# PSUM placement and ordering of the four latent-query tiles at the end of the MLA prologue

A Trainium2 kernel in raw Bass, reviewed for correctness before it was run.

## The reference

~~~python
import jax, jax.numpy as jnp
from jax import lax
import numpy as np
D_MODEL = 2048
BATCH = 1
SEQ = 256
DEPTH = 2
GRID_W = 64
CTX_LEN = 256
N_MIXERS = 2
MIXER_MLA = 0
MIXER_FOURIER = 1
N_MLA_LAYERS = (DEPTH + 1) // 2
N_FNO_LAYERS = DEPTH // 2
N_HEADS = 16
Q_LORA = 512
KV_LORA = 512
QK_NOPE = 128
QK_ROPE = 64
V_DIM = 128
ROPE_BASE = 10000.0
Q_BLOCK = 128
SM_SCALE = (QK_NOPE + QK_ROPE) ** -0.5
FNO_GROUPS = 8
FNO_GROUP_DIM = D_MODEL // FNO_GROUPS
D_FF = 5632
CONV_W = 3
NORM_EPS = 1e-6
N_MOD = 6
kernel_name = "hybrid_mla_fnet_convffn_dit"
def _rmsnorm(x, g):
    xf = x.astype(jnp.float32)
    y = xf * lax.rsqrt(jnp.mean(xf * xf, axis=-1, keepdims=True) + NORM_EPS)
    return (y * g.astype(jnp.float32)).astype(x.dtype)
def _ada(cond, w, b):
    m = jax.nn.silu(cond) @ w + b
    m = m.reshape(m.shape[:-1] + (N_MOD, D_MODEL))
    return jnp.split(m, N_MOD, axis=-2)
def _modulate(h, shift, scale):
    return h * (1 + scale) + shift
def _axial_rope_tables(n, dtype):
    rows = n // GRID_W
    r, col = jnp.meshgrid(jnp.arange(rows, dtype=jnp.float32),
                          jnp.arange(GRID_W, dtype=jnp.float32), indexing="ij")
    r = r.reshape(-1)
    col = col.reshape(-1)
    half = QK_ROPE // 2
    inv_freq = jnp.power(ROPE_BASE, -jnp.arange(0, half, 2, dtype=jnp.float32) / half)
    ang_r = r[:, None] * inv_freq
    ang_c = col[:, None] * inv_freq
    ang = jnp.concatenate([ang_r, ang_r, ang_c, ang_c], axis=-1)
    return jnp.cos(ang).astype(dtype), jnp.sin(ang).astype(dtype)
def _rotate_axial(u):
    half = QK_ROPE // 2
    q = half // 2
    a1, a2 = u[..., :q], u[..., q:half]
    b1, b2 = u[..., half:half + q], u[..., half + q:]
    return jnp.concatenate([-a2, a1, -b2, b1], axis=-1)
def _apply_rope(u, cos, sin):
    return u * cos + _rotate_axial(u) * sin
def _mla_down(h, w_dqkv):
    d = h @ w_dqkv
    return d[..., :Q_LORA], d[..., Q_LORA:Q_LORA + KV_LORA], d[..., Q_LORA + KV_LORA:]
def _mla_queries(c_q, g_q, w_uq):
    b, n, _ = c_q.shape
    q = (_rmsnorm(c_q, g_q) @ w_uq).reshape(b, n, N_HEADS, QK_NOPE + QK_ROPE)
    return q[..., :QK_NOPE], q[..., QK_NOPE:]
def _mla_keys(c_kv, g_kv, w_ukv):
    b, n, _ = c_kv.shape
    kv = (_rmsnorm(c_kv, g_kv) @ w_ukv).reshape(b, n, N_HEADS, QK_NOPE + V_DIM)
    return kv[..., :QK_NOPE], kv[..., QK_NOPE:]
def _attend(qn, qr, kn, kr, v):
    s = jnp.einsum("bqhd,bkhd->bhqk", qn, kn) + jnp.einsum("bqhr,bkr->bhqk", qr, kr)
    p = jax.nn.softmax(s.astype(jnp.float32) * SM_SCALE, axis=-1).astype(v.dtype)
    return jnp.einsum("bhqk,bkhd->bqhd", p, v)
def _mla(hx, hc, w_dqkv, g_q, g_kv, w_uq, w_ukv, w_o, cos, sin, ctx_out):
    b, n, _ = hx.shape
    cq_x, ckv_x, kr_x = _mla_down(hx, w_dqkv)
    qn_x, qr_x = _mla_queries(cq_x, g_q, w_uq)
    qr_x = _apply_rope(qr_x, cos[None, :, None, :], sin[None, :, None, :])
    kn_x, v_x = _mla_keys(ckv_x, g_kv, w_ukv)
    kr_x = _apply_rope(kr_x, cos[None], sin[None])
    cq_c, ckv_c, kr_c = _mla_down(hc, w_dqkv)
    kn_c, v_c = _mla_keys(ckv_c, g_kv, w_ukv)
    kn = jnp.concatenate([kn_c, kn_x], axis=1)
    kr = jnp.concatenate([kr_c, kr_x], axis=1)
    v = jnp.concatenate([v_c, v_x], axis=1)
    nb = n // Q_BLOCK
    def to_blocks(t):
        return jnp.moveaxis(t.reshape((b, nb, Q_BLOCK) + t.shape[2:]), 1, 0)
    def block(qs):
        qn_b, qr_b = qs
        return _attend(qn_b, qr_b, kn, kr, v)
    o = lax.map(block, (to_blocks(qn_x), to_blocks(qr_x)))
    o = jnp.moveaxis(o, 0, 1).reshape(b, n, N_HEADS * V_DIM)
    yx = o @ w_o
    yc = None
    if ctx_out:
        qn_c, qr_c = _mla_queries(cq_c, g_q, w_uq)
        oc = _attend(qn_c, qr_c, kn_c, kr_c, v_c)
        yc = oc.reshape(b, hc.shape[1], N_HEADS * V_DIM) @ w_o
    return yx, yc
def _fourier_mix(h, w):
    b, n, _ = h.shape
    hg = h.astype(jnp.float32).reshape(b, n, FNO_GROUPS, FNO_GROUP_DIM)
    f = jnp.fft.fft2(hg, axes=(1, 3), norm="ortho").real
    return f.reshape(b, n, D_MODEL).astype(h.dtype) @ w
def _dwconv3(u, w, bias):
    up = jnp.pad(u, ((0, 0), (1, 1), (0, 0)))
    return up[:, :-2] * w[0] + up[:, 1:-1] * w[1] + up[:, 2:] * w[2] + bias
def _conv_ffn(h, w_up, conv_w, conv_b, w_down):
    u = _dwconv3(h @ w_up, conv_w, conv_b)
    val, gate = jnp.split(u, 2, axis=-1)
    return (val * jax.nn.silu(gate)) @ w_down
def setup_inputs(seed: int = 0) -> dict:
    key = jax.random.key(seed)
    ks = jax.random.split(key, 20)
    nrm = jax.random.normal
    f32 = jnp.float32
    D = D_MODEL
    return {
        "x": nrm(ks[0], (BATCH, SEQ, D), f32),
        "c": nrm(ks[1], (BATCH, D), f32),
        "ctx": nrm(ks[2], (BATCH, CTX_LEN, D), f32),
        "c_ctx": nrm(ks[3], (D,), f32),
        "ada_w": nrm(ks[4], (DEPTH, D, N_MOD * D), f32) * D ** -0.5,
        "ada_b": nrm(ks[5], (DEPTH, N_MOD * D), f32) * 0.02,
        "norm1_g": 1.0 + 0.02 * nrm(ks[6], (DEPTH, D), f32),
        "norm2_g": 1.0 + 0.02 * nrm(ks[7], (DEPTH, D), f32),
        "mla_w_dqkv": nrm(ks[8], (N_MLA_LAYERS, D, Q_LORA + KV_LORA + QK_ROPE), f32) * D ** -0.5,
        "mla_q_norm_g": 1.0 + 0.02 * nrm(ks[9], (N_MLA_LAYERS, Q_LORA), f32),
        "mla_kv_norm_g": 1.0 + 0.02 * nrm(ks[10], (N_MLA_LAYERS, KV_LORA), f32),
        "mla_w_uq": nrm(ks[11], (N_MLA_LAYERS, Q_LORA, N_HEADS * (QK_NOPE + QK_ROPE)), f32) * Q_LORA ** -0.5,
        "mla_w_ukv": nrm(ks[12], (N_MLA_LAYERS, KV_LORA, N_HEADS * (QK_NOPE + V_DIM)), f32) * KV_LORA ** -0.5,
        "mla_w_o": nrm(ks[13], (N_MLA_LAYERS, N_HEADS * V_DIM, D), f32) * (N_HEADS * V_DIM) ** -0.5,
        "fno_w": nrm(ks[14], (N_FNO_LAYERS, D, D), f32) * D ** -0.5,
        "ffn_w_up": nrm(ks[15], (DEPTH, D, 2 * D_FF), f32) * D ** -0.5,
        "ffn_conv_w": nrm(ks[16], (DEPTH, CONV_W, 2 * D_FF), f32) * CONV_W ** -0.5,
        "ffn_conv_b": nrm(ks[17], (DEPTH, 2 * D_FF), f32) * 0.02,
        "ffn_w_down": nrm(ks[18], (DEPTH, D_FF, D), f32) * D_FF ** -0.5,
        "final_norm_g": 1.0 + 0.02 * nrm(ks[19], (D,), f32),
    }
def reference(x, c, ctx, c_ctx, ada_w, ada_b, norm1_g, norm2_g, mla_w_dqkv, mla_q_norm_g,
              mla_kv_norm_g, mla_w_uq, mla_w_ukv, mla_w_o, fno_w, ffn_w_up, ffn_conv_w,
              ffn_conv_b, ffn_w_down, final_norm_g):
    n = x.shape[1]
    cos, sin = _axial_rope_tables(n, x.dtype)
    for i in range(DEPTH):
        kind = i % N_MIXERS
        j = i // N_MIXERS
        ctx_later = any(l % N_MIXERS == MIXER_MLA for l in range(i + 1, DEPTH))
        sh1, sc1, g1, sh2, sc2, g2 = _ada(c, ada_w[i], ada_b[i])
        hx = _modulate(_rmsnorm(x, norm1_g[i]), sh1, sc1)
        hc = None
        if kind == MIXER_MLA or ctx_later:
            csh1, csc1, cg1, csh2, csc2, cg2 = _ada(c_ctx, ada_w[i], ada_b[i])
            hc = _modulate(_rmsnorm(ctx, norm1_g[i]), csh1, csc1)
        if kind == MIXER_MLA:
            yx, yc = _mla(hx, hc, mla_w_dqkv[j], mla_q_norm_g[j], mla_kv_norm_g[j], mla_w_uq[j],
                          mla_w_ukv[j], mla_w_o[j], cos, sin, ctx_later)
        else:
            yx = _fourier_mix(hx, fno_w[j])
            yc = _fourier_mix(hc, fno_w[j]) if ctx_later else None
        x = x + g1 * yx
        x = x + g2 * _conv_ffn(_modulate(_rmsnorm(x, norm2_g[i]), sh2, sc2),
                               ffn_w_up[i], ffn_conv_w[i], ffn_conv_b[i], ffn_w_down[i])
        if ctx_later:
            ctx = ctx + cg1 * yc
            ctx = ctx + cg2 * _conv_ffn(_modulate(_rmsnorm(ctx, norm2_g[i]), csh2, csc2),
                                        ffn_w_up[i], ffn_conv_w[i], ffn_conv_b[i], ffn_w_down[i])
    return _rmsnorm(x, final_norm_g)
_drawn_inputs = setup_inputs
def setup_inputs(seed=0):
    import zlib
    import numpy as np
    out = dict(_drawn_inputs(seed))
    spreads = {}
    factors = {'norm1_g': 6.941,
     'norm2_g': 2.841,
     'mla_q_norm_g': 8.0,
     'mla_kv_norm_g': 8.0,
     'ffn_conv_b': 3.589,
     'final_norm_g': 2.922}
    for name, (base, spread) in spreads.items():
        noise = np.random.default_rng([zlib.crc32(name.encode()), seed]).standard_normal(out[name].shape)
        drawn = base * np.exp(spread * noise) if base else spread * noise
        out[name] = __import__('jax').numpy.asarray(drawn.astype(out[name].dtype))
    for name, factor in factors.items():
        out[name] = (out[name] * factor).astype(out[name].dtype)
    return out
~~~

## The kernel before

This version failed with a data race:

~~~text
PsumBankConflict: PSUM bank conflict (core 0): Activation READ(bank5) and the earlier PE WRITE(bank5) both use PSUM bank 5, partitions 0-31, and nothing orders them: the earlier instruction is PE instruction #968 and engine Activation is only synchronized with PE instructions through #949. Two engines may not access one 2048-byte PSUM bank within the same 32-partition quadrant at the same time, reads included and whether or not their bytes overlap (here partitions 0-127 on PE and 0-127 on Activation): the bank is one single-ported RAM per partition and the hardware does not arbitrate. On trn2 the NEFF runs to completion and NRT reports TRAINIUM_NC_ERROR_TYPE_PSUM_COLLISION (NRT_EXEC_COMPLETED_WITH_ERR, code 1004), a colliding read can return corrupted data and a colliding Activation or DVE write is mostly dropped; measured for every pairing of a PE write, an Activation read or write and a DVE read or write in one block, clean across quadrants and across banks. Order the two with a semaphore wait, or put them on different banks. (neuron-cc's scheduler fences such pairs, in a pass concourse does not run; Tile serializes the accesses to each PSUM bank.)
Prior Instruction I-7813 :  PE Matmult out=[dt.float32@bank5_set+256:[[512, 128], [1, 256]]] in=[dt.float32r@h_hi_50_set+1536:[[4096, 128], [1, 256]], dt.float32r@w_hi_56_set+768:[[4096, 128], [1, 128]]] start_tensor_calc=False stop_tensor_calc=False tile_size=(128, 128) tile_position=(0, 0) 
[cut]
~~~

Parts that the change does not touch are left out, as marked.

~~~python
from contextlib import ExitStack
import numpy as np
import concourse.bass as bass
from concourse import mybir
P = 128
D = 2048
KT = D // P
SEQ = 256
NTOK = 2 * SEQ
HEADS = 16
LORA = 512
LT = LORA // P
ROPE = 64
VD = 128
SM_SCALE = (128 + ROPE) ** -0.5
EPS = 1e-6
D_FF = 5632
FT = D_FF // P
PARTS = (32, 12)
UNIT = P
CH = 8 * UNIT
RING = 4
EARLY_RING = 2 * RING
GRID_W = 64
QUARTERS = 4
QK = KT // QUARTERS
MODS_EARLY = 2 * QUARTERS
def prologue():
# ... lines 29 to 34 left out
    plan += [("kr", 0, 0), ("kr", 0, 1), ("ckv", QUARTERS - 1, 0), ("ckv", QUARTERS - 1, 1)]
    return plan + [("cq", t, e) for t in range(LT) for e in range(2)]
PLAN = prologue()
C_OF = {step: c for c, step in enumerate(PLAN)}
N_PRO = len(PLAN)
C_RAW = N_PRO - 2
C_HEAD = N_PRO
N_HEAD = 2 * HEADS
C_WO = C_HEAD + N_HEAD
C_FFN0 = C_WO + 2 * KT
N_FFN = FT * 4 + FT * KT // 8
C_FNO = C_FFN0 + N_FFN
C_FFN1 = C_FNO + 2 * KT
N_CHUNKS = C_FFN1 + N_FFN
SH1, SC1, G1, SH2, SC2, G2 = range(6)
ADA_BLOCKS = [(G1, 1), (SC2, 1), (SH2, 1), (G2, 2), (6 + SC1, 2), (6 + SH2, 1), (6 + SC2, 1), (6 + G2, 1)]
B_DQKV, B_HEADS, B_WO, B_UP0, B_DOWN0, B_PART0, B_FNO, B_UP1 = range(8)
ADA_AT = [0]
for _first, _n in ADA_BLOCKS:
    ADA_AT.append(ADA_AT[-1] + 32 * _n)
N_ADA = ADA_AT[-1]
def backbone(nc, xT, ctxT, cond, ada_late, ada_b, gains, lat_gains, weights, conv, consts, rope,
             dft, outT):
    f32, f32r = mybir.dt.float32, mybir.dt.float32r
    ALU, ACT, AX = mybir.AluOpType, mybir.ActivationFunctionType, mybir.AxisListType
    es = ExitStack()
    with es:
        base = -(-nc.sbuf_base // 64) * 64
        room = nc.sbuf_usable_end - base
        es.enter_context(nc.sbuf_tensor("arena", [P, (room - 64) // 4], f32))
        cursor = [0]
        def at(name, shape, dtype, offset):
            return nc.alloc_sbuf_tensor_at(name, shape, dtype, offset=base + offset)
        def place(name, shape, dtype=f32):
            offset = cursor[0]
            cursor[0] += -(-4 * int(np.prod(shape[1:])) // 32) * 32
            assert cursor[0] <= room - 64, (name, cursor[0], room)
            return at(name, shape, dtype, offset)
        x = place("x", [P, KT, SEQ])
        h_hi = place("h_hi", [P, KT, SEQ], f32r)
# ... lines 75 to 84 left out
        rs_at = cursor[0]
        rstd = place("rstd", [P, NTOK])
        sq = place("sq", [P, NTOK])
        sqt_at = cursor[0]
        sqt = place("sqt", [P, 2, SEQ])
        cq_sq = at("cq_sq", [P, LT, SEQ], f32, rs_at + 4 * NTOK)
        conv_at = cursor[0]
        conv_s = place("conv_s", [P, 2 * FT, 4])
# ... lines 93 to 107 left out
        ident, ones = const_s[:, 0, :], const_s[:, 1, :]
        phase_at = cursor[0]
        ckv_hi = place("ckv_hi", [P, LT, NTOK], f32r)
        o = cursor[0]
        ckv_lo = place("ckv_lo", [P, LT, NTOK], f32r)
        ckv = at("ckv", [P, LT, NTOK], f32, o)
        cq_hi = place("cq_hi", [P, LT, SEQ], f32r)
        o = cursor[0]
        cq_lo = place("cq_lo", [P, LT, SEQ], f32r)
        cq = at("cq", [P, LT, SEQ], f32, o)
        kr_hi = place("kr_hi", [P, 2, NTOK], f32r)
        kr_lo = place("kr_lo", [P, 2, NTOK], f32r)
        heads_at = cursor[0]
        qn_hi = place("qn_hi", [P, 2, SEQ], f32r)
        qn_lo = place("qn_lo", [P, 2, SEQ], f32r)
        kn_hi = place("kn_hi", [P, 2, NTOK], f32r)
        kn_lo = place("kn_lo", [P, 2, NTOK], f32r)
        v_hi = place("v_hi", [P, 2, 4, 2 * VD], f32r)
        v_lo = place("v_lo", [P, 2, 4, 2 * VD], f32r)
        qr_hi = place("qr_hi", [P, 2, SEQ], f32r)
        qr_lo = place("qr_lo", [P, 2, SEQ], f32r)
        pt_at = cursor[0]
        pt_hi = place("pt_hi", [P, 4, SEQ], f32r)
        pt_lo = place("pt_lo", [P, 4, SEQ], f32r)
        rope_s = place("rope_s", [P, 2 * SEQ + P + 2])
        cos, sin, rot = rope_s[:, 0:SEQ], rope_s[:, SEQ:2 * SEQ], rope_s[:, 2 * SEQ:2 * SEQ + P]
        pairing = rope_s[0:4, 2 * SEQ + P:]
        early_rows = at("early_rows", [P, QUARTERS, CH], f32, phase_at)
        hc_hi = at("hc_hi", [P, KT, SEQ], f32r, heads_at)
        ctx_sq = at("ctx_sq", [P, KT, SEQ], f32, heads_at)
        hc_lo = at("hc_lo", [P, KT, SEQ], f32r, heads_at + 4 * KT * SEQ)
        ctx_s = at("ctx_s", [P, KT, SEQ], f32, heads_at + 4 * KT * SEQ)
        kro = at("kro", [P, NTOK], f32, pt_at + 2048)
        krt = at("krt", [P, SEQ], f32, pt_at + 4096)
        assert heads_at + 8 * KT * SEQ <= pt_at + 2048
        prob = at("prob", [P, 2, NTOK], f32, rs_at)
        qraw = at("qraw", [P, SEQ], f32, sqt_at)
        tq = at("tq", [P, SEQ], f32, sqt_at + 4 * SEQ)
        diag = at("diag", [P, 2, P], f32, conv_at)
        cursor[0] = phase_at
        a_hi = place("a_hi", [P, PARTS[0], SEQ], f32r)
        a_lo = place("a_lo", [P, PARTS[0], SEQ], f32r)
        cv = place("cv", [P, 2, 2, SEQ])
        ga = at("ga", [P, SEQ], f32, rs_at + 12 * SEQ)
        acc1 = place("acc1", [P, D])
        cursor[0] = phase_at
        ab_hi = place("ab_hi", [P, 2, 2, 2 * SEQ], f32r)
        cursor[0] = phase_at + 4 * PARTS[1] * SEQ
        dft_hi = place("dft_hi", [P, 2, 3 * SEQ], f32r)
        o = cursor[0]
        dft_lo = place("dft_lo", [P, 2, 3 * SEQ], f32r)
        dft_s = at("dft_s", [P, 2, 3 * SEQ], f32, o)
        assert cursor[0] <= phase_at + 4 * PARTS[0] * SEQ
        ab_lo = place("ab_lo", [P, 2, 2, 2 * SEQ], f32r)
        f_hi = place("f_hi", [P, KT, SEQ], f32r)
        f_lo = place("f_lo", [P, KT, SEQ], f32r)
        bank = [es.enter_context(nc.psum_tensor(f"bank{i}", [P, 512], f32)) for i in range(8)]
        sem = lambda name: es.enter_context(nc.semaphore(name))
        raw_in = [sem(f"raw_in{s}") for s in range(RING)]
        ada_in = [sem(f"ada_in{s}") for s in range(RING)]
        early_in = [sem(f"early_in{s}") for s in range(EARLY_RING)]
        cond_in, x_in, ctx_in, const_in, small_in, conv_in, dft_in = (
            sem(n) for n in ("cond_in", "x_in", "ctx_in", "const_in", "small_in", "conv_in", "dft_in"))
        stored = sem("stored")
        hi_done, lo_done, chunk_used = sem("hi_done"), sem("lo_done"), sem("chunk_used")
        silu_c_done, silu_split, ada_used = sem("silu_c_done"), sem("silu_split"), sem("ada_used")
        rows_out, rows_turned = sem("rows_out"), sem("rows_turned")
        acc_cleared, ada_summed, mod_done, scl_done = (
            sem("acc_cleared"), sem("ada_summed"), sem("mod_done"), sem("scl_done"))
        sq_done, sqt_done, norm_summed, var_done, std_done, rstd_done = (
            sem(n) for n in ("sq_done", "sqt_done", "norm_summed", "var_done", "std_done", "rstd_done"))
        sq0_done, lat_sq = sem("sq0_done"), sem("lat_sq")
        pre_done, h_hi_done, h_ready = sem("pre_done"), sem("h_hi_done"), sem("h_ready")
        lat_pre, lat_hi, lat_ready = sem("lat_pre"), sem("lat_hi"), sem("lat_ready")
        kr_taken, kr_rot, kr_step, kr_hi_done, kr_ready, kr_zero = (
            sem("kr_taken"), sem("kr_rot"), sem("kr_step"), sem("kr_hi_done"), sem("kr_ready"), sem("kr_zero"))
        tile_done, tile_taken, y_done, y_free = sem("tile_done"), sem("tile_taken"), sem("y_done"), sem("y_free")
        proj_done, proj_taken, kq_hi, v_hi_done, rope_step, qr_hi_done, qr_ready = (
            sem(n) for n in ("proj_done", "proj_taken", "kq_hi", "v_hi_done", "rope_step", "qr_hi_done", "qr_ready"))
        s_done, mx_done, negmax_done, exp_done, rinv_done, diag_done = (
            sem(n) for n in ("s_done", "mx_done", "negmax_done", "exp_done", "rinv_done", "diag_done"))
        t_done, pt_hi_done, pt_ready, o_done, o_hi_done, o_taken = (
            sem(n) for n in ("t_done", "pt_hi_done", "pt_ready", "o_done", "o_hi_done", "o_taken"))
        mid_done, left_done, silu_done, gated, a_hi_done, a_ready = (
            sem(n) for n in ("mid_done", "left_done", "silu_done", "gated", "a_hi_done", "a_ready"))
        dft_hi_done, dft_ready, ab_done, ab_hi_done, ab_ready, f_hi_done = (
            sem(n) for n in ("dft_hi_done", "dft_ready", "ab_done", "ab_hi_done", "ab_ready", "f_hi_done"))
        T_UP0, T_DFT = 4, 4 + 2 * FT
        T_UP1 = T_DFT + KT
        Y_WO, Y_FFN0 = 0, KT
        Y_FNO, Y_FFN1 = Y_FFN0 + 2 * KT, Y_FFN0 + 3 * KT
        NRM_KV, NRM_Q, NRM_L0F, NRM_L1, NRM_L1F, NRM_OUT = 2, 3, 4, 5, 6, 7
        H_L0F, H_L1, H_L1F, H_OUT = 32, 48, 64, 80
        SQ_ADDS = KT - 1
        FOURIER_AT = (5, 9, 13)
        MOD_G2 = (MODS_EARLY + 4, MODS_EARLY + 8)
        def one(ap):
            return ap.rearrange("p o n -> p (o n)")
        def row(t, i):
            return one(t[:, bass.ds(i, 1), :])
        def source(c):
            return early[:, c % EARLY_RING, :] if c < C_RAW else raw[:, c % RING, :]
        def early_bank(g, e):
            return 4 + (2 * g + e) % 3
        def cq_bank(t):
            return bank[4 + t // 2][:, (t % 2) * SEQ:(t % 2 + 1) * SEQ]
        PRE_AT = {4: (0, 1), 5: (2, 3), 6: (4,), 7: (5,), 8: (6,), 9: (7,)}
        HI_AT = {5: (0, 1), 6: (2, 3), 7: (4,), 8: (5,), 9: (6,), 10: (7,)}
        LO_AT = {5: (0,), 6: (1, 2), 7: (3,), 8: (4,), 9: (5,), 10: (6,), 11: (7,)}
        def proj_index(n):
            return 6 + 4 * n
        def proj_at(n):
            return 3 + 2 * n
        def head_chunk(n):
            return C_HEAD + 3 + 2 * n
        B_K, B_Q, B_V, B_R = 0, 1, (2, 0), 2
        block = es.enter_context(nc.Block())
        @block.sync
        def _(sp):
            def load_chunk(c, slot):
                sp.dma_start(raw[:, slot, :], one(weights[bass.ds(c, 1), :, :].rearrange("o p n -> p o n")))\
                    .then_inc(raw_in[slot], 16)
            def load_early(c):
                sp.dma_start(early[:, c % EARLY_RING, :], weights[c, :, :]).then_inc(early_in[c % EARLY_RING], 16)
            def follow_split(c, slot):
                if isinstance(c, int) and c + RING >= N_CHUNKS:
                    return
                sp.wait_ge(lo_done, c + 1)
                load_chunk(c + RING, slot)
            def follow_ada(a, slot):
                if isinstance(a, int) and a + RING >= N_ADA:
                    return
                sp.wait_ge(ada_used, a + 1)
                sp.dma_start(ada[:, slot, :], one(ada_late[bass.ds(a + RING, 1), :, :].rearrange("o p n -> p o n")))\
                    .then_inc(ada_in[slot], 16)
            sp.dma_start(cond_s[:, :, :], cond).then_inc(cond_in, 16)
            sp.dma_start(const_s[:, :, :], consts).then_inc(const_in, 16)
            for c in range(2):
                load_early(c)
            sp.dma_start(ctx_s[:, :, :], ctxT).then_inc(ctx_in, 16)
            for c in range(2, 4):
                load_early(c)
            sp.dma_start(x[:, :, :], xT).then_inc(x_in, 16)
            for c in range(4, EARLY_RING):
                load_early(c)
            sp.dma_start(gain_s[:, :, :], gains).then_inc(small_in, 16)
            sp.dma_start(lgain_s[:, :, :], lat_gains).then_inc(small_in, 16)
            sp.dma_start(bias_s[:, :, :], ada_b).then_inc(small_in, 16)
            sp.dma_start(rope_s[:, :], rope).then_inc(small_in, 16)
            for c in range(EARLY_RING, C_RAW):
                sp.wait_ge(lo_done, c - EARLY_RING + 1)
                load_early(c)
            for c in range(C_RAW, C_RAW + RING):
                sp.wait_ge(lo_done, c - EARLY_RING + 1)
                load_chunk(c, c % RING)
            for s in range(RING):
                sp.wait_ge(lo_done, C_RAW - RING + s + 1)
                sp.dma_start(ada[:, s, :], ada_late[s, :, :]).then_inc(ada_in[s], 16)
            for c in range(C_RAW, C_HEAD + 3):
                follow_split(c, c % RING)
            def heads(n0, limit):
                for s in range(4):
                    for e in range(4):
                        follow_ada(4 * (n0 + s) + e, e)
                    for e in range(2):
                        if limit is None or C_HEAD + 7 + 2 * (n0 + s) + e <= limit:
                            follow_split(C_HEAD + 7 + 2 * (n0 + s) + e, (C_HEAD + 7 + 2 * s + e) % RING)
            for n0 in range(0, HEADS, 4):
                heads(n0, C_WO + 3)
            sp.wait_ge(t_done, 2 * HEADS)
            sp.dma_start(conv_s[:, :, :], conv[0]).then_inc(conv_in, 16)
            def square(c0, b):
                with sp.Fori(0, KT // 2) as i:
                    for t in range(2):
                        for e in range(2):
                            follow_ada(ADA_AT[b] + 4 * i + 2 * t + e, 2 * t + e)
                        for e in range(2):
                            follow_split(c0 + 4 * i + 2 * t + 4 + e, (c0 + 2 * t + e) % RING)
            def ffn(c0, layer):
                def up(c, a):
                    for s in range(2):
                        if a is not None:
                            for e in range(2):
                                follow_ada(a + 2 * s + e, 2 * s + e)
                        for e in range(4):
                            follow_split(c + 4 * s + 4 + e, (c0 + e) % RING)
                if layer == 0:
                    with sp.Fori(0, 16) as i:
                        up(c0 + 8 * i, ADA_AT[B_UP0] + 4 * i)
                else:
                    with sp.Fori(0, 7) as i:
                        up(c0 + 8 * i, ADA_AT[B_UP1] + 4 * i)
                    up(c0 + 56, ADA_AT[B_UP1] + 28)
                    with sp.Fori(8, 16) as i:
                        up(c0 + 8 * i, None)
                c1 = c0 + 4 * PARTS[0]
                with sp.Fori(0, 8) as i:
                    for t in range(2):
                        if layer == 0:
                            for e in range(4):
                                follow_ada(ADA_AT[B_DOWN0] + 8 * i + 4 * t + e, e)
                        for e in range(4):
                            follow_split(c1 + 8 * i + 4 * t + 4 + e, (c1 + e) % RING)
                c2 = c1 + 2 * PARTS[0]
                with sp.Fori(0, PARTS[1] // 2) as i:
                    up(c2 + 8 * i, ADA_AT[B_PART0] + 4 * i if layer == 0 else None)
                c3 = c2 + 4 * PARTS[1]
                if layer == 0:
                    sp.wait_ge(chunk_used, c2)
                    sp.dma_start(dft_s[:, :, :], dft).then_inc(dft_in, 16)
                for t in range(8):
# ... lines 319 to 359 left out
        def _(act):
# ... lines 361 to 396 left out
            for c, (kind, g, k) in enumerate(PLAN):
                split_early(c)
                if kind == "ada" and g == 0:
                    if 3 <= k < 11:
                        piece_squares((k - 3) // 4, (k - 3) % 4)
                    if k == 14:
                        std(1, NTOK)
                if kind == "ada" and g:
                    if k == 1:
# ... lines 406 to 415 left out
                if kind == "cq" and (g, k) in ((0, 1), (1, 0)):
                    act.wait_ge(chunk_used, C_OF["ckv", QUARTERS - 1, g] + 1)
                    for t in (2 * g, 2 * g + 1):
                        act.activation(acc0[:, t * NTOK:(t + 1) * NTOK], bank[t][:, :], ACT.Square).then_inc(lat_sq, 1)
                if kind == "cq" and (g, k) == (1, 1):
                    act.wait_ge(kr_step, 3)
                    act.copy(kr_hi[0:ROPE, 0, :], kro[0:ROPE, :]).then_inc(kr_hi_done, 1)
                    act.copy(kr_hi[ROPE:P, 1, :], kro[ROPE:P, :]).then_inc(kr_hi_done, 1)
                if kind == "cq" and (g, k) == (2, 1):
                    std(2, NTOK)
            def cq_square(t):
                act.wait_ge(chunk_used, C_OF["cq", t, 1] + 1)
# ... lines 428 to 571 left out
        def _(dve):
# ... lines 573 to 633 left out
            def first_pre(g, j):
                k, context = QK * g + j // 2, j % 2 == 0
                dst, src, i, cols = (ctx_s, ctx_s, 1, slice(0, SEQ)) if context else (h_pre, x, 0, slice(SEQ, NTOK))
                dve.scalar_tensor_tensor(dst[:, k, :], src[:, k, :], scl[:, i, k:k + 1], rstd[:, cols],
                                         ALU.mult, ALU.mult).then_inc(pre_done, 1)
# ... lines 639 to 647 left out
            def kr_turn():
                dve.wait_ge(kr_rot, 1)
                dve.tensor_tensor(krt[:, :], bank[7][:, 0:SEQ], sin, ALU.mult).then_inc(kr_step, 1)
                dve.tensor_tensor(kro[:, SEQ:NTOK], kro[:, SEQ:NTOK], cos, ALU.mult).then_inc(kr_step, 1)
                dve.wait_ge(kr_step, 2)
                dve.tensor_tensor(kro[:, SEQ:NTOK], kro[:, SEQ:NTOK], krt[:, :], ALU.add).then_inc(kr_step, 1)
                dve.memset(kr_hi[ROPE:P, 0, :].bitcast(f32), 0.0).then_inc(kr_zero, 1)
                dve.memset(kr_lo[ROPE:P, 0, :].bitcast(f32), 0.0).then_inc(kr_zero, 1)
# ... lines 656 to 662 left out
            def kv_normalise():
                invert(2, NTOK)
                for m in range(LT):
                    dve.scalar_tensor_tensor(ckv[:, m, :], bank[m][:, :], lgain_s[:, 1, m:m + 1], rstd[:, :],
                                             ALU.mult, ALU.mult).then_inc(lat_pre, 1)
            for c, (kind, g, k) in enumerate(PLAN):
                split_early(c)
                if kind == "ada" and g == 0:
                    if k == 13:
                        dve.wait_ge(norm_summed, 2)
                        variance(NTOK, D)
                    if k == 15:
                        invert(1, NTOK)
                if kind == "ada" and g:
                    if k == 3:
# ... lines 678 to 696 left out
                if kind == "cq":
# ... lines 698 to 703 left out
                    if (g, k) == (2, 0):
                        dve.wait_ge(norm_summed, NRM_KV + 1)
                        variance(NTOK, LORA)
                    if (g, k) == (2, 1):
                        kv_normalise()
# ... lines 709 to 841 left out
            def ffn(c0, T0, P0, layer):
# ... lines 843 to 867 left out
                def single(b):
                    def ops(i, s):
                        for e in range(2):
                            ada_step(b, 2 * i + s, 2 * s + e, ADA_AT[b] + 4 * i + 2 * s + e)
                    return ops
                def none(i, s):
                    pass
# ... lines 875 to 962 left out
                                         ALU.mult, ALU.mult).then_inc(pre_done, 1)
        @block.tensor
        def _(pe):
            def product(out, slot, u, hi_part, lo_part, first, last):
                wh = w_hi[:, slot, u * UNIT:(u + 1) * UNIT]
                wl = w_lo[:, slot, u * UNIT:(u + 1) * UNIT]
                pe.matmul(out, wh, hi_part, start=first, stop=False)
                pe.matmul(out, wh, lo_part, start=False, stop=False)
                return pe.matmul(out, wl, hi_part, start=False, stop=last)
            def moving(out, a_h, a_l, b_h, b_l, first, last):
                pe.matmul(out, a_h, b_h, start=first, stop=False)
                pe.matmul(out, a_h, b_l, start=False, stop=False)
                return pe.matmul(out, a_l, b_h, start=False, stop=last)
            def residual_sum(round_):
                pe.wait_ge(sq_done, SQ_ADDS * (round_ + 1))
                pe.matmul(bank[6][:, 0:SEQ], ones, sq[:, 0:SEQ], start=True, stop=False)
                pe.wait_ge(sqt_done, KT * (round_ + 1))
                pe.matmul(bank[6][:, 0:SEQ], ones, sqt[:, 1, :], start=False, stop=True)\
                    .then_inc(norm_summed, 1)
            def lat_sum(squares, cols, need):
                pe.wait_ge(lat_sq, need)
                for t in range(LT):
                    mm = pe.matmul(bank[6][:, 0:cols], ones, squares[:, t, :], start=(t == 0), stop=(t == LT - 1))
                mm.then_inc(norm_summed, 1)
            def ada_sum(b):
                pe.wait_ge(ada_used, ADA_AT[b + 1])
                for n in range(ADA_BLOCKS[b][1]):
                    acc = (acc0, acc1)[n]
                    for j in range(KT):
                        mm = pe.matmul(bank[7][:, n * KT + j:n * KT + j + 1], acc[:, j * P:(j + 1) * P],
                                       ones[:, 0:1], start=True, stop=True)
                mm.then_inc(ada_summed, 1)
            def turn(g):
                if g == 0:
                    pe.wait_ge(small_in, 16 * 4)
                pe.wait_ge(rows_out, 2 * g + 2)
                for j in range(2 * QK):
                    at_col = 2 * (KT * (j // QK) + QK * g + j % QK)
                    mm = pe.matmul(bank[7][:, at_col:at_col + 2], early_rows[0:4, g, j * P:(j + 1) * P], pairing,
                                   start=True, stop=True)
                mm.then_inc(rows_turned, 1)
            def first_sums(n, r):
                src = (ctx_sq, h_pre)[n]
                pe.wait_ge(sq0_done, 4 * n + r + 1)
                for k in range(QK * r, QK * r + QK):
                    mm = pe.matmul(bank[6][:, n * SEQ:(n + 1) * SEQ], ones, src[:, k, :],
                                   start=(k == 0), stop=(k == KT - 1))
                if r == 3:
                    mm.then_inc(norm_summed, 1)
            def early_rows_of(c, g, k):
                pe.wait_ge(lo_done, c + 1)
                if k == 0 and g == 1:
                    pe.wait_ge(var_done, 1)
                for w in (w_hi, w_lo):
                    for e in range(2):
                        if k == 0 and 2 * g + e > 2 and w is w_hi:
                            pe.wait_ge(rows_out, 2 * g - 2 + e)
                        mm = pe.matmul(bank[early_bank(g, e)][0:4, :], silu_s[:, k, :],
                                       w[:, c % RING, e * 512:(e + 1) * 512],
                                       start=(k == 0 and w is w_hi), stop=(k == KT - 1 and w is w_lo))
                mm.then_inc(chunk_used, 1)
            def both_streams(out, slot, u, k):
                product(out[:, 0:SEQ], slot, u, hc_hi[:, k, :], hc_lo[:, k, :], k == 0, False)
                return product(out[:, SEQ:NTOK], slot, u, h_hi[:, k, :], h_lo[:, k, :], False, k == KT - 1)
            def latent_kv(c, g, half):
                pe.wait_ge(lo_done, c + 1)
                for u in range(8):
                    t, k = 2 * half + u // QK, QK * g + u % QK
                    if half == 0 and u < QK:
                        pe.wait_ge(h_ready, 2 * (k + 1))
                    mm = both_streams(bank[t][:, :], c % RING, u, k)
                mm.then_inc(chunk_used, 1)
            def rope_keys(c, half):
                pe.wait_ge(lo_done, c + 1)
                for u in range(8):
                    k = 8 * half + u
                    if k == 4:
                        turn(QUARTERS - 1)
                    if k >= KT - QK:
                        pe.wait_ge(h_ready, 2 * (k + 1))
                    mm = both_streams(bank[6][:, :], c % RING, u, k)
                mm.then_inc(chunk_used, 1)
            def latent_q(c, t, half):
                pe.wait_ge(lo_done, c + 1)
                for u in range(8):
                    k = 8 * half + u
                    mm = product(cq_bank(t), c % RING, u, h_hi[:, k, :], h_lo[:, k, :], k == 0, k == KT - 1)
                mm.then_inc(chunk_used, 1)
            pe.wait_ge(const_in, 16)
            pe.wait_ge(silu_split, 2)
            for c, (kind, g, k) in enumerate(PLAN):
                if kind == "ada":
                    early_rows_of(c, g, k)
                    if g == 0 and 4 <= k < 12:
                        first_sums((k - 4) // 4, (k - 4) % 4)
                    if g and k == 1:
                        turn(g - 1)
                elif kind == "ckv":
                    latent_kv(c, g, k)
                    if g == QUARTERS - 1 and k == 1:
                        pe.wait_ge(kr_taken, 1)
                        pe.matmul(bank[7][:, 0:SEQ], rot, kro[:, SEQ:NTOK], start=True, stop=True).then_inc(kr_rot, 1)
                elif kind == "kr":
                    rope_keys(c, k)
                else:
                    latent_q(c, g, k)
                    if (g, k) == (0, 1):
                        lat_sum(acc0[:, :].rearrange("p (t n) -> p t n", t=LT), NTOK, LT)
            def values(buf, slot, c, q, halves=(0, 1)):
                pe.wait_ge(lo_done, c + 1)
                for e in halves:
                    if not (isinstance(q, int) and q == 0):
                        pe.wait_ge(proj_taken, q - 2 + e)
                    for t in range(2):
                        tok = slice((2 * e + t) * P, (2 * e + t + 1) * P)
                        for k in range(LT):
                            w = slice(2 * k * UNIT, 2 * (k + 1) * UNIT)
                            mm = moving(bank[B_V[e]][:, t * 2 * VD:(t + 1) * 2 * VD], ckv_hi[:, k, tok],
                                        ckv_lo[:, k, tok], w_hi[:, slot, w], w_lo[:, slot, w], k == 0, k == LT - 1)
                    mm.then_inc(chunk_used if e else proj_done, 1)
            def keys(slot, c, k_free):
                pe.wait_ge(lo_done, c + 1)
                pe.wait_ge(proj_taken, k_free)
                for k in range(LT):
                    mm = product(bank[B_K][:, :], slot, k, ckv_hi[:, k, :], ckv_lo[:, k, :], k == 0, k == LT - 1)
                mm.then_inc(proj_done, 1)
            def queries(slot, q_free):
                if q_free:
                    pe.wait_ge(proj_taken, q_free)
                for k in range(LT):
                    mm = product(bank[B_Q][:, 0:SEQ], slot, 4 + k, cq_hi[:, k, :], cq_lo[:, k, :], k == 0, k == LT - 1)
                mm.then_inc(chunk_used, 1)
            def rope_queries(slot, c, q):
                pe.wait_ge(lo_done, c + 1)
                pe.wait_ge(proj_taken, q - 1)
                for k in range(LT):
                    mm = product(bank[B_R][:, 0:SEQ], slot, k, cq_hi[:, k, :], cq_lo[:, k, :], k == 0, k == LT - 1)
                mm.then_inc(chunk_used, 1)
            def rotate(q):
                pe.wait_ge(proj_taken, q + 1)
                pe.matmul(bank[B_R][:, 0:SEQ], rot, qraw[:, :], start=True, stop=True).then_inc(proj_done, 1)
            def scores(n, s):
                buf, pair = s % 2, (s // 2) % 2
                pe.wait_ge(proj_taken, 4 * n + 5 - s % 2)
                for qt in range(2):
                    rows = slice(qt * P, (qt + 1) * P)
                    out = bank[4 + qt][:, :]
                    q_hi, q_lo = qn_hi[:, buf, rows], qn_lo[:, buf, rows]
                    r_hi, r_lo = qr_hi[:, pair, rows], qr_lo[:, pair, rows]
                    pe.matmul(out, q_lo, kn_hi[:, buf, :], start=True, stop=False)
                    pe.matmul(out, q_hi, kn_lo[:, buf, :], start=False, stop=False)
                    pe.matmul(out, r_lo, kr_hi[:, buf, :], start=False, stop=False)
                    pe.matmul(out, r_hi, kr_lo[:, buf, :], start=False, stop=False)
                    pe.matmul(out, r_hi, kr_hi[:, buf, :], start=False, stop=False)
                    pe.matmul(out, q_hi, kn_hi[:, buf, :], start=False, stop=True).then_inc(s_done, 1)
            pe.wait_ge(lat_ready, LT)
            values(0, C_HEAD % RING, C_HEAD, 0, (0,))
            lat_sum(cq_sq, SEQ, 2 * LT)
            values(0, C_HEAD % RING, C_HEAD, 0, (1,))
            keys((C_HEAD + 2) % RING, C_HEAD + 2, 2)
            pe.wait_ge(lat_ready, 2 * LT)
            rope_queries((C_HEAD + 1) % RING, C_HEAD + 1, 2)
            queries((C_HEAD + 2) % RING, 0)
            rotate(2)
            pe.wait_ge(kr_ready, 2)
            pe.wait_ge(kr_zero, 4)
            pe.wait_ge(qr_ready, 1)
            scores(0, 0)
            def step(n, s, p, last):
                buf, pair, odd = s % 2, (s // 2) % 2, s % 2
                q, c = proj_index(n), head_chunk(n)
                slots = [(C_HEAD + 3 + 2 * s + e) % RING for e in range(2)]
                if odd and last < 0:
                    rope_queries(slots[0], c, q)
                if n == HEADS // 2:
                    ada_sum(0)
                if last < 1:
                    keys(slots[odd], c + odd, q if odd else q - 2)
                    queries(slots[odd], q - 2 if odd else q - 1)
                if odd and last < 0:
                    rotate(q)
                for qt in range(2):
                    pe.wait_ge(diag_done, 2 * n + qt + 1)
                    for t in range(4):
                        mm = pe.matmul(bank[6 + qt][:, t * P:(t + 1) * P], prob[:, qt, t * P:(t + 1) * P],
                                       diag[:, qt, :], start=True, stop=True)
                    mm.then_inc(t_done, 1)
                if not odd and last < 0:
                    values((s // 2 + 1) % 2, slots[1], c + 1, q + 2)
                if last < 1:
                    if odd:
                        pe.wait_ge(qr_ready, p + 1)
                    scores(n + 1, (s + 1) % 4)
                pe.wait_ge(pt_ready, 2 * n + 2)
                pe.wait_ge(o_taken, n + 1)
                v = slice(buf * VD, (buf + 1) * VD)
                for t in range(4):
                    mm = moving(bank[3][:, 0:SEQ], v_hi[:, pair, t, v], v_lo[:, pair, t, v], pt_hi[:, t, :],
                                pt_lo[:, t, :], t == 0, t == 3)
                mm.then_inc(o_done, 1)
            for n in range(HEADS):
                step(n, n % 4, (n + 1) // 2, (n > 13) + (n > 14) - 1)
            ada_sum(1)
            def square(c0, Y0, hh, hl):
                with pe.Fori(0, KT // 2) as i:
                    for t in range(2):
                        pe.wait_ge(y_free, Y0 + 2 * i + t + 1)
                        for k in range(KT):
                            e = 2 * t + k // 8
                            if k % 8 == 0:
                                pe.wait_ge(lo_done, c0 + 4 * i + e + 1)
# ... lines 1174 to 1256 left out
            def back(g):
                for m in range(2):
                    T = T_DFT + 2 * g + m
# ... lines 1260 to 1279 left out
def tile_blocks(w):
    k, m = w.shape
    return w.reshape(k // P, P, m // P, P).transpose(2, 0, 1, 3)
def as_chunks(blocks):
    return blocks.reshape(-1, 8, P, P).transpose(0, 2, 1, 3).reshape(-1, P, CH)
def weight_stream(early, w_dqkv, w_uq, w_ukv, w_o, fno_w, w_up, w_down):
    out = np.empty((N_CHUNKS, P, CH), np.float32)
# ... lines 1287 to 1303 left out
    def kq(h):
        return as_chunks(np.concatenate([tile_blocks(kv[:, h, :P])[0], tile_blocks(q[:, h, :P])[0]]))
    def values(p):
        w = kv[:, 2 * p:2 * p + 2, P:].reshape(LT, P, 2 * VD)
        return w.transpose(1, 0, 2).reshape(1, P, CH)
    def rope_q(p):
        w = np.zeros((8, P, P), np.float32)
        w[:LT] = tile_blocks(q[:, 2 * p:2 * p + 2, P:].reshape(LORA, P))[0]
        return as_chunks(w)
    put(values(0))
    put(rope_q(0))
# ... lines 1315 to 1333 left out
    assert at[0] == N_CHUNKS
    return out
def constants():
    ident_ones = np.stack([np.eye(P), np.ones((P, P))], 1).astype(np.float32)
# ... lines 1338 to 1354 left out
    dft = np.concatenate([c, s, -s], 1).reshape(2, P, 3 * SEQ).transpose(1, 0, 2).astype(np.float32)
    return ident_ones, rope, dft
def kernel(**inputs):
    import numpy as _np
# ... lines 1359 to 1362 left out
    def columns(v):
        return _np.moveaxis(v.reshape(v.shape[:-1] + (-1, P)), -1, 0)
    ident_ones, rope, dft = constants()
    aw = g["ada_w"].reshape(2, D, 6, D)
# ... lines 1367 to 1390 left out
    for name, a in arrays.items():
        arrays[name] = a = _np.ascontiguousarray(a)
        args.append(nc.dram_tensor(name, a.shape, _mybir.dt.from_np(a.dtype), kind="ExternalInput").ap())
    out = nc.dram_tensor("outT", (P, KT, SEQ), _mybir.dt.float32, kind="ExternalOutput").ap()
    backbone(nc, *args, out)
    r = _run(nc, [arrays], core_ids=[0])
    got = r.results[0]["outT"]
    return _np.ascontiguousarray(got.transpose(2, 1, 0)).reshape(1, SEQ, D)
~~~

## The change

The prologue computes four latent-query tiles on the PE while ScalarE squares finished tiles for the RMS norm. The change gives the last two tiles separate PSUM banks, so that ScalarE can square one while the PE still accumulates the next. The last tile takes the first half of bank 7, which earlier held the rotated key part. A wait on `kr_step` makes the PE hold back until VectorE has consumed that rotation.

~~~diff
--- before.py
+++ after.py
@@ -209,9 +209,9 @@
             return early[:, c % EARLY_RING, :] if c < C_RAW else raw[:, c % RING, :]
         def early_bank(g, e):
             return 4 + (2 * g + e) % 3
         def cq_bank(t):
-            return bank[4 + t // 2][:, (t % 2) * SEQ:(t % 2 + 1) * SEQ]
+            return (bank[4][:, 0:SEQ], bank[4][:, SEQ:NTOK], bank[5][:, 0:SEQ], bank[7][:, 0:SEQ])[t]
         PRE_AT = {4: (0, 1), 5: (2, 3), 6: (4,), 7: (5,), 8: (6,), 9: (7,)}
         HI_AT = {5: (0, 1), 6: (2, 3), 7: (4,), 8: (5,), 9: (6,), 10: (7,)}
         LO_AT = {5: (0,), 6: (1, 2), 7: (3,), 8: (4,), 9: (5,), 10: (6,), 11: (7,)}
         def proj_index(n):
@@ -1064,8 +1064,10 @@
                         pe.matmul(bank[7][:, 0:SEQ], rot, kro[:, SEQ:NTOK], start=True, stop=True).then_inc(kr_rot, 1)
                 elif kind == "kr":
                     rope_keys(c, k)
                 else:
+                    if (g, k) == (LT - 1, 0):
+                        pe.wait_ge(kr_step, 1)
                     latent_q(c, g, k)
                     if (g, k) == (0, 1):
                         lat_sum(acc0[:, :].rearrange("p (t n) -> p t n", t=LT), NTOK, LT)
             def values(buf, slot, c, q, halves=(0, 1)):
~~~

## The check

The check is the build for the chip, then a run in the instruction-level simulator with its race detector on. The run must end, and the outputs must be finite and agree with the reference within bounds. The ways it can end:

A. it passes
B. a data race: two accesses to the same memory (SBUF, PSUM or DRAM) that nothing orders, a PSUM bank conflict among them
C. a semaphore race: a wait that different increments can meet, or an increment or clear that is not ordered with a wait and can change what the wait sees
D. deadlock or hang: instructions wait on each other for ever, whether the build finds the cycle, the simulator stops, or the run times out
E. NaN or inf turns up in an output or on the way
F. wrong values: finite, but they differ from the reference by more than the check allows
G. a read of memory that was never written or still holds another tile's data, or an access out of bounds
H. the build refuses the kernel: no space, an operand or instruction that the hardware rules do not allow, or a check of the builder such as low-precision accumulation
I. the chip stops the program with an error

## The review, before the run

**The old fault.** The reported PE write has `h_hi` at +1536 (k = 6) and `w_hi` at +768 (slot 0, u = 6). `PLAN` has 64 + 8 + 2 + 8 = 82 chunks, so slot 0 in the query tail is chunk 76 or chunk 80; the output at bank 5, +256, makes it chunk 80, which is tile 3, half 0. That matmul is the 19th of the chunk, so #950 is the chunk's first. ScalarE was synchronized through #949, the end of tile 2. The conflict was therefore `cq_square(2)` reading bank 5 while tile 3 filled the other half of the same bank. The Trainium skill's PSUM page says that disjoint columns do not help within one bank and quadrant.

**Bank 5 now.** It holds only tile 2. After `chunk_used` reaches 80, the PE next writes bank 7, then bank 2. The next bank 5 write is `scores(0, 0)`, behind `pe.wait_ge(lat_ready, 2 * LT)`. Safe.

**Bank 4.** Tiles 0 and 1 still share it. Assuming ScalarE squares the tiles in order, the earlier run executed tiles 0 and 1 before stopping at tile 2. All PE writes of tile 1 precede #949, so an unordered pair there would have been reported first. Also, if the operand ring holds four chunks, splitting chunk 81 needs `chunk_used` at 78, the end of tile 1. Safe.

**Bank 7, before the write.** The prior occupant is the `rot` product, read by `dve.tensor_tensor(krt[:, :], bank[7][:, 0:SEQ], sin, ALU.mult).then_inc(kr_step, 1)`. This is the first increment of `kr_step`, and the visible waits for 2 and 3 agree with that count. `pe.wait_ge(kr_step, 1)` therefore proves the read is complete. Earlier `turn` results lie before `rot`, and the earlier run got past that point.

**Bank 7, after the write.** `cq_square(3)` waits for `chunk_used` 82 and increments `lat_sq`. The PE requires 8 in `lat_sum(cq_sq, SEQ, 2 * LT)`. VectorE's normalisation read must precede `lat_ready` 8. The next PE write to bank 7 is the transpose of step 0, after both waits. `ada_sum(0)` comes only at head 8. Safe.

**Deadlock through the new wait.** ScalarE at (1, 1) already waits for `kr_step` 3 before it can split chunk 78 onward. The earlier run reached chunk 80, so `kr_turn` completes without needing tile 3. The wait adds no cycle.

**Semaphore identity.** The visible `kr_step` increments come from VectorE in program order, and nothing clears them. No other engine's increment is visible.

**Accumulation bits.** Tile 3 starts with `k == 0`, which clears bank 7's bits; no group is open there. Tile 1 clears bank 4's bits after tile 0 has finished. Shapes remain [128, 256] fp32, within one bank.

**SBUF overlays.** `cq_sq` covers exactly `sq` and `sqt` (4096 bytes). `qraw` and `tq` overlap its second half, but they are filled after `rope_queries`, which follows `lat_sum` on the PE. `prob` overlaps `rstd` and `sq`, but scores start after `lat_ready` 8.

**Bank 6.** The second `lat_sum` overwrites the KV sum. VectorE reads that sum in `variance(NTOK, LORA)` before `kv_normalise`, and the PE has waited for `lat_ready` LT first. Safe if that increment follows the normalisation.

**Numerics.** Operands, order of sums and the hi/lo split are unchanged; only the PSUM address moved.

**Least trusted place.** The ScalarE and VectorE code that consumes the query tiles is cut. A consumer that spelled out `bank[4 + t // 2]` instead of calling `cq_bank(t)` would read the unwritten second half of bank 5. The shared helper makes that unlikely. The second risk is everything after PE #968, such as the initial `o_taken` increment needed at head 0, which the failing run never exercised.

Chances: A 67%, B 13%, C 3%, D 5%, E 1%, F 7%, G 2%, H 1%, I 1%.

Forecast: A

## The result

The version deadlocked.

~~~text
DeadlockException: Deadlock detected!
simulate(): machine quiescent with 16 timeline(s) still parked — deadlock:
  core 0 I-1539: parked on SemWait { wait: SyncWait { sync_type: semaphore, id: 178, ant_name: Some("o_taken"), wait_mode: sem_ge_imm, wait_value: Some(17), wait_reg: None }, receive_overhead_ns: 8 }
  core 0 I-2317: parked on SemWait { wait: SyncWait { sync_type: semaphore, id: 101, ant_name: Some("raw_in1"), wait_mode: sem_ge_imm, wait_value: Some(48), wait_reg: None }, receive_overhead_ns: 4 }
  core 0 I-319: parked on SemWait { wait: SyncWait { sync_type: semaphore, id: 125, ant_name: Some("lo_done"), wait_mode: sem_ge_imm, wait_value: Some(90), wait_reg: None }, receive_overhead_ns: 0 }
  core 0 I-4265: parked on SemWait { wait: SyncWait { sync_type: semaphore, id: 124, ant_name: Some("hi_done"), wait_mode: sem_ge_imm, wait_value: Some(90), wait_reg: None }, receive_overhead_ns: 7 }
  core 0 I-4267: parked on DeviceAcquire { device: Engine { engine: DVE, component: WAIT_STAGE }, role: OTHER, parts: DeviceParts { mask: 65535, mode: 0 } }
  core 0 I-4269: parked on DeviceAcquire { device: Engine { engine: DVE, component: WAIT_STAGE }, role: OTHER, parts: DeviceParts { mask: 65535, mode: 0 } }
  core 0 I-4271: parked on DeviceAcquire { device: Engine { engine: DVE, component: WAIT_STAGE }, role: OTHER, parts: DeviceParts { mask: 65535, mode: 0 } }
  core 0 I-4273: parked on DeviceAcquire { device: Engine { engine: DVE, component: WAIT_STAGE }, role: OTHER, parts: DeviceParts { mask: 65535, mode: 0 } }
  core 0 I-4275: parked on DeviceAcquire { device: Engine { engine: DVE, component: WAIT_STAGE }, role: OTHER, parts: DeviceParts { mask: 65535, mode: 0 } }
  core 0 I-4277: parked on DeviceAcquire { device: Engine { engine: DVE, component: WAIT_STAGE }, role: OTHER, parts: DeviceParts { mask: 65535, mode: 0 } }
  core 0 I-4279: parked on DeviceAcquire { device: Engine { engine: DVE, component: WAIT_STAGE }, role: OTHER, parts: DeviceParts { mask: 65535, mode: 0 } }
  core 0 I-4281: parked on DeviceAcquire { device: Engine { engine: DVE, component: WAIT_STAGE }, role: OTHER, parts: DeviceParts { mask: 65535, mode: 0 } }
  core 0 I-8062: parked on SemWait { wait: SyncWait { sync_type: semaphore, id: 175, ant_name: Some("pt_ready"), wait_mode: sem_ge_imm, wait_value: Some(2), wait_reg: None }, receive_overhead_ns: 12 }
  Core 0: DVE waits for ACT, ACT waits for SP, SP waits for DVE.
  The program has branches, so an instruction said to be still to come may never run.
  Core 0:
~~~

## The repair

A later version passed the same check. Against the failing version:

~~~diff
--- before.py
+++ after.py
@@ -257,19 +257,19 @@
             for c in range(EARLY_RING, C_RAW):
                 sp.wait_ge(lo_done, c - EARLY_RING + 1)
                 load_early(c)
             for c in range(C_RAW, C_RAW + RING):
                 sp.wait_ge(lo_done, c - EARLY_RING + 1)
                 load_chunk(c, c % RING)
             for s in range(RING):
                 sp.wait_ge(lo_done, C_RAW - RING + s + 1)
                 sp.dma_start(ada[:, s, :], ada_late[s, :, :]).then_inc(ada_in[s], 16)
-            for c in range(C_RAW, C_HEAD + 3):
+            for c in range(C_RAW, C_HEAD + 7):
                 follow_split(c, c % RING)
             def heads(n0, limit):
                 for s in range(4):
                     for e in range(4):
                         follow_ada(4 * (n0 + s) + e, e)
                     for e in range(2):
                         if limit is None or C_HEAD + 7 + 2 * (n0 + s) + e <= limit:
                             follow_split(C_HEAD + 7 + 2 * (n0 + s) + e, (C_HEAD + 7 + 2 * s + e) % RING)
             for n0 in range(0, HEADS, 4):
~~~

## Why

The fault is a gap in the weight loads that SP issues. It lies outside the changed lines and stands in the listing of the version before as well. That version's run stopped on the bank conflict at PE #968, in the prologue, before the gap could matter.

**Which chunks SP loads.** `PLAN` has 82 chunks, so `C_RAW` is 80 and `C_HEAD` is 82. The tool agrees: the first `follow_split` in `heads(0, ...)` has c = `C_HEAD + 7` = 89 and waits for `lo_done` 90, the value on which I-319 is parked.

- `for c in range(C_RAW, C_RAW + RING):` loads chunks 80 to 83.
- `for c in range(C_RAW, C_HEAD + 3):` runs c = 80 to 84. Each trip does `load_chunk(c + RING, slot)`, so it loads 84 to 88.
- `follow_split(C_HEAD + 7 + 2 * (n0 + s) + e, ...)` starts at c = 89, so its first load is chunk 93.

No trip has c = 85, 86, 87 or 88, so chunks 89 to 92 are never loaded. Nothing later makes up for it: the loads after the heads have higher numbers.

**How the message arises.** Chunk 89 uses slot 89 % 4 = 1. Slot 1 receives chunks 81 and 85, which brings `raw_in1` to 32. The third use of the slot needs 48, the value on which I-2317 is parked.

In SP's code order, the wait for `lo_done` 90 stands before the load of chunk 93. That load is the next one into slot 1, so it is the one that would raise `raw_in1` to 48. By the tool's chain ACT waits for SP, so ACT is the engine held at `raw_in1` 48. It cannot make the high half of chunk 89, which is what would bring `hi_done` to 90. DVE waits for that at I-4265 and so cannot bring `lo_done` to 90. SP waits for `lo_done` 90 and never reaches the load. The tool says the same: "DVE waits for ACT, ACT waits for SP, SP waits for DVE."

**The other parked instructions.** The eight DVE entries on `WAIT_STAGE` are queued on the same engine. I-8062 waits for `pt_ready` 2, which is `2 * n + 2` at n = 0, so PE is in the first head step. It had passed the wait for `kr_step` and the split chunks 85 and 86. It is a victim outside the tool's cycle. The `o_taken` 17 wait (I-1539) is in code that is left out, and the tool does not place it in the cycle either.

**The repair.** Its one changed line makes the range end at `C_HEAD + 7`. Now c runs from 80 to 88 and loads 84 to 92, and `heads` continues at c = 89 with chunk 93. Chunks 80 to 93 then have one load each, in order. This cures the fault, because the missing data is now brought in, and the later version passed. The `cq_bank` tuple and the `kr_step` wait have no part in the deadlock. They let the run get beyond the old conflict.

Merely removing SP's wait would be no cure (not run). Chunk 93 would then raise `raw_in1` to 48, and ACT would split it as chunk 89.

**Not settled.** The split code of ACT and DVE is left out. Why DVE reaches the split of chunk 89 before `pt_ready` is 2 cannot be read from the lines shown. The cycle does not depend on it.

## On a chip

It would hang on a chip too: the semaphore counts are in the program itself, and chunk 89 has no load that could satisfy the wait. The Trainium skill's page on debugging hangs names an unsatisfiable set of semaphore waits as a cause of kernel hangs. There the run would end in an execution timeout. No chip run is shown.

## The review in hindsight

The review closed the deadlock question with "The wait adds no cycle." That is true of the new `kr_step` wait, and PE did get past it. But that paragraph examined only the new wait, though the version before had stopped at PE #968 and everything after that point was untested.

The review itself named "everything after PE #968" as the second risk. Its only example was the initial `o_taken` increment, and it left D at 5%. PE stopped at `pt_ready` 2, just ahead of that `o_taken` wait, so the run says nothing about the example.

The gap could be found in printed lines. The review had already counted 82 chunks, so `C_HEAD` was known. Writing out the arguments of `follow_split` in order gives 80 to 84 from `range(C_RAW, C_HEAD + 3)`, then 89 onward from `C_HEAD + 7`. With `RING = 4`, the loads jump from chunk 88 to chunk 93. `head_chunk(n)` is 85 + 2n, so `step` needs chunk 89 at n = 2. The review counted semaphores around the changed banks but never counted the chunk loads on SP.

The bank analysis is consistent with the run, which reported no new conflict before it stopped.

## What to carry to other kernels

When a fix removes the fault that ended an earlier run, treat all code after that point as never tested, and check its counts as for new code. For a ring of buffers fed by several loops, write out the index each loop loads and check that each loop begins exactly where the one before ended. A gap at a seam can leave a consumer waiting for a semaphore value that a later, held-back load would supply; if that load is not held back, the consumer can take the wrong data.
